# A change to a kernel

A Trainium2 kernel in Tile. Each change is traced through the code before it is run; then its result is given, and at the end why.

## The inputs

From the reference program:

~~~python
D_MODEL = 2048
BATCH = 1
SEQ = 256
DEPTH = 1
DEC_BATCH = 8
DEC_SEQ = 1
PAST_LEN = 256
PAGE_SIZE = 128
N_HEADS = 8
HEAD_DIM = 128
KV_HEADS = 2
HPG = N_HEADS // KV_HEADS
ATTN_DIM = N_HEADS * HEAD_DIM
KV_DIM = KV_HEADS * HEAD_DIM
POOL_DIM = D_MODEL - ATTN_DIM
POOL_WINDOWS = (2, 4, 8, 16)
POOL_GROUPS = len(POOL_WINDOWS)
POOL_GW = POOL_DIM // POOL_GROUPS
POOL_BUF = max(POOL_WINDOWS) - 1
N_BRANCH = 3
PROJ_DIM = ATTN_DIM + 2 * N_BRANCH * KV_DIM + N_BRANCH * N_HEADS + POOL_DIM
ROT_DIM = HEAD_DIM // 4
ROPE_THETA = 500000.0
CMP_LEN = 32
CMP_STRIDE = 16
CMP_HID = HEAD_DIM
SEL_BLOCK = 64
SEL_TOPK = 16
WINDOW = 512
WIN_QBLK = 128
SEL_QBLK = 64
D_FF = 4 * D_MODEL
EPS = 1e-6
SCALE = HEAD_DIM ** -0.5
FORCE_SCORE = 1e4
NEG_INF = -1e30
kernel_name = 'nsa_pool_hybrid_step'
_drawn_inputs = setup_inputs
def setup_inputs(seed: int = 0) -> dict:
    key = jax.random.key(seed)
    ks = jax.random.split(key, 24)
    f32 = jnp.float32
    nrm = lambda k, shape, scale: jax.random.normal(k, shape, f32) * scale
    gain = lambda k: 1.0 + 0.05 * jax.random.normal(k, (DEPTH, D_MODEL), f32)
    n_pages = PAST_LEN // PAGE_SIZE
    n_used = DEC_BATCH * n_pages
    n_phys = n_used + max(1, n_used // 4)
    wb = min(WINDOW, PAST_LEN)
    page_table = jax.random.permutation(ks[5], n_phys)[:n_used].reshape(DEC_BATCH, n_pages).astype(jnp.int32)
    return {
        'x_prompt': nrm(ks[0], (BATCH, SEQ, D_MODEL), 1.0),
        'x_sample': nrm(ks[1], (DEC_BATCH, DEC_SEQ, D_MODEL), 1.0),
        'cache_kv': nrm(ks[2], (DEPTH, n_phys, PAGE_SIZE, 4, KV_HEADS, HEAD_DIM), 1.0),
        'state_win_kv': nrm(ks[3], (DEPTH, DEC_BATCH, wb, 2, KV_HEADS, HEAD_DIM), 1.0),
        'state_pool': nrm(ks[4], (DEPTH, DEC_BATCH, POOL_BUF, POOL_DIM), 1.0),
        'page_table': page_table,
        'norm_mix_pre': gain(ks[6]),
        'w_in': nrm(ks[7], (DEPTH, D_MODEL, PROJ_DIM), D_MODEL ** -0.5),
        'cmp_pos_k': nrm(ks[8], (DEPTH, CMP_LEN, HEAD_DIM), 0.1),
        'cmp_w1_k': nrm(ks[9], (DEPTH, CMP_LEN * HEAD_DIM, CMP_HID), (CMP_LEN * HEAD_DIM) ** -0.5),
        'cmp_w2_k': nrm(ks[10], (DEPTH, CMP_HID, HEAD_DIM), CMP_HID ** -0.5),
        'cmp_pos_v': nrm(ks[11], (DEPTH, CMP_LEN, HEAD_DIM), 0.1),
        'cmp_w1_v': nrm(ks[12], (DEPTH, CMP_LEN * HEAD_DIM, CMP_HID), (CMP_LEN * HEAD_DIM) ** -0.5),
        'cmp_w2_v': nrm(ks[13], (DEPTH, CMP_HID, HEAD_DIM), CMP_HID ** -0.5),
        'pool_w': nrm(ks[14], (DEPTH, POOL_GROUPS, POOL_GW, POOL_GW), POOL_GW ** -0.5),
        'pool_scale': 0.5 + 0.1 * jax.random.normal(ks[15], (DEPTH, POOL_DIM), f32),
        'w_o': nrm(ks[16], (DEPTH, D_MODEL, D_MODEL), D_MODEL ** -0.5),
        'norm_mix_post': gain(ks[17]),
        'norm_mlp_pre': gain(ks[18]),
        'w_up': nrm(ks[19], (DEPTH, D_MODEL, D_FF), D_MODEL ** -0.5),
        'w_down': nrm(ks[20], (DEPTH, D_FF, D_MODEL), D_FF ** -0.5),
        'norm_mlp_post': gain(ks[21]),
    }
def setup_inputs(seed=0):
    import zlib
    import numpy as np
    out = dict(_drawn_inputs(seed))
    spreads = {}
    factors = {'cmp_pos_k': 8.0}
    for name, (base, spread) in spreads.items():
        noise = np.random.default_rng([zlib.crc32(name.encode()), seed]).standard_normal(out[name].shape)
        drawn = base * np.exp(spread * noise) if base else spread * noise
        out[name] = __import__('jax').numpy.asarray(drawn.astype(out[name].dtype))
    for name, factor in factors.items():
        out[name] = (out[name] * factor).astype(out[name].dtype)
    return out
~~~

## The kernel

This version passes the check below. Parts that the changes do not touch are left out, as marked.

~~~python
from contextlib import ExitStack
import numpy as np
import concourse.bass as bass
import concourse.tile as tile
from concourse import mybir
from concourse._compat import with_exitstack
F32 = mybir.dt.float32
F32R = mybir.dt.float32r
I32 = mybir.dt.int32
AF = mybir.ActivationFunctionType
ALU = mybir.AluOpType
AX = mybir.AxisListType
D = 2048
SEQ = 256
NB = 8
T = SEQ + NB
HD = 128
NH = 8
KT = D // 128
# ... lines 20 to 29 left out
FFC = 16
# ... lines 31 to 39 left out
NCST = _n
def _constants():
# ... lines 42 to 57 left out
    tq = np.arange(256).reshape(2, 128)
    ok = (n16[None, None, :] < NCMP) & (16 * n16[None, None, :] + 31 <= tq[:, :, None])
# ... lines 60 to 82 left out
    for i, w in enumerate(POOLW):
# ... lines 84 to 91 left out
def nsa_pool_step(ctx: ExitStack, tc: tile.TileContext, ins, outs):
    nc = tc.nc
    (x_p, x_s, cache, st_win, st_pool, ptab, g_mix_pre, w_in, pos_k, w1_k, w2_k, pos_v, w1_v, w2_v,
     pool_w, pool_sc, w_o, g_mix_post, g_mlp_pre, w_up, w_down, g_mlp_post, cst) = ins
    (y_p, y_s, kv_p, kv_s, win_p, win_s, pool_p, pool_s) = outs
    ctx.enter_context(tc.manual_schedule())
    def pool(stack, name, bufs, side="left", **kw):
        return stack.enter_context(tc.tile_pool(name=name, bufs=bufs, side=side, reuse_waits="tile", **kw))
    PS = bass.MemoryType.PSUM
    const = pool(ctx, "const", 1)
    big = pool(ctx, "big", 1)
    wp = pool(ctx, "wp", 3)
# ... lines 104 to 106 left out
    def pmain():
        return ps_main.tile([128, 512], F32, name="pm", tag="pm")
    def pmisc():
        return ps_misc.tile([128, 512], F32, name="px", tag="px")
    def pacc(tag):
        return ps_acc.tile([128, 512], F32, name="pa", tag=tag)
    cs = const.tile([128, NCST], F32, name="cs")
    def C(name, rows=128):
        o, w = _OFF[name]
        return cs[:rows, o:o + w]
    ident = C("ident")
    zst, tst, hst, ast, mst = ExitStack(), ExitStack(), ExitStack(), ExitStack(), ExitStack()
    zp = pool(zst, "zp", 1, side="right")
    tp = pool(tst, "tp", 2, side="right")
    hp = pool(hst, "hp", 1)
    h_hi = hp.tile([128, KT, T], F32R, name="h_hi")
    h_lo = hp.tile([128, KT, T], F32R, name="h_lo")
    xT = big.tile([128, KT, T], F32, name="xT", tag="X")
    allk = list(range(KT))
    plan, raws, halves = [], {}, {}
# ... lines 127 to 134 stand in the diff
    def dma_to(n):
        while done["dma"] < min(n, len(plan)):
            i = done["dma"]
            src, a, b = plan[i]
            raw = wp.tile([128, 2048], F32, name="raw", tag="raw")
            dst = raw[:, :a * b].rearrange("p (a b) -> p a b", a=a)
            for f in with_x.get(i, [(0, a)]):
                if callable(f):
                    f()
                else:
# ... lines 145 to 180 stand in the diff
        nc.tensor.matmul(out, wl, xh, start=False, stop=last)
# ... lines 182 to 194 stand in the diff
                    prods = [(k, m, p) for k in range(2) for m in range(4) for p in ("hh", "hl", "lh")]
                    if h == 0:
                        prods[:12] = [(0, m, p) for ps_ in (("hh", "lh"), ("hl",)) for m in range(4) for p in ps_]
                for m in range(4):
                    if before:
                        before(2 * ci + h, m)
                    for i in range(6 * m, 6 * m + 6):
                        k, m_, p = prods[i]
                        w, x = wh if p[0] == "h" else wl, xh if p[1] == "h" else xl
                        nc.tensor.matmul(ps[m_][:, :T], w[:, k, m_ * 128:(m_ + 1) * 128], x[:, k0 + 2 * h + k, :],
                                         start=ci == 0 and h == 0 and k == 0 and p == "hh",
                                         stop=ci == n - 1 and h == 1 and k == 1 and p == "lh")
                    end = ci == n - 1 and h == 1
# ... lines 208 to 214 stand in the diff
    clock = {"now": 0, "n": 0, "main": 0}
    waiting = []
    def later(d, fn):
        waiting.append((clock["now"] + d, clock["n"], fn))
        clock["n"] += 1
    def tick():
        clock["now"] += 1
        due = sorted(w for w in waiting if w[0] <= clock["now"])
        waiting[:] = [w for w in waiting if w[0] > clock["now"]]
        for _, _, fn in due:
            fn()
    def flush():
        while waiting:
            tick()
    streams, places = {}, {k: list(v) for k, v in AT.items()}
# ... lines 230 to 234 left out
    def step(n, m):
        for _ in range(m):
            next(streams[n], None)
        del places[n][:m]
    def run(main):
        for _ in main:
            tick()
            for n in streams:
                step(n, sum(p <= clock["main"] for p in places[n]))
            clock["main"] += 1
    def chain(*gens):
        for g_ in gens:
            yield from g_
    z_kvc = lin_plan(w_in, 0, 1024, allk)
    z_kvs = lin_plan(w_in, 0, 1536, allk)
    ck = [chunk(w1_k[0, c * 2048:(c + 1) * 2048, :].rearrange("(k p) f -> p k f", p=128), 16, 128) for c in range(2)]
    z_kvw = lin_plan(w_in, 0, 2048, allk)
    z_u0 = lin_plan(w_in, 0, 2584, allk)
    cv = [chunk(w1_v[0, c * 2048:(c + 1) * 2048, :].rearrange("(k p) f -> p k f", p=128), 16, 128) for c in range(2)]
    z_u1 = lin_plan(w_in, 0, 3096, allk)
    p_0 = chunk(pool_w[0, 0:2].rearrange("c (k p) e -> p (c k) e", p=128), 4, 256)
    z_q0 = lin_plan(w_in, 0, 0, allk)
# ... lines 257 to 267 stand in the diff
    g_rows = tp.tile([72, 128], F32, name="g_rows", tag="g_rows", bufs=1)
    x_pieces = x_p[0].rearrange("(i p) (c f) -> p c i f", p=128, f=512)
    def load_x(c, a=0, b=512):
        nc.sync.dma_start(xr[c // 2][:, c % 2, :, a:b], x_pieces[:, c, :, a:b])
    def g_load(i):
        gv = (g_mix_pre, g_mix_post, g_mlp_pre, g_mlp_post, pool_sc)[i]
        n = 8 if i == 4 else 16
        nc.sync.dma_start(g_rows[16 * i:16 * i + n, :], gv.rearrange("o (k p) -> (o k) p", p=128))
    load_x(0, 0, 256)
    nc.scalar.dma_start(cs[:, :128], cst[:, :128])
    nc.scalar.dma_start(xs_rows, x_s.rearrange("b o (c p) -> (b o c) p", p=128))
    dma_to(3)
    load_x(3)
    pt_i = const.tile([1, 16], I32, name="pt_i")
    pes = [tp.tile([32, 128], F32, name=f"pe{i}", bufs=1) for i in range(2)]
    w2t = [tp.tile([128, 128], F32, name=f"w2t{i}", bufs=1) for i in range(2)]
    def load_rest():
# ... lines 285 to 288 left out
        for t_, src in ((pes[0], pos_k), (pes[1], pos_v), (w2t[0], w2_k), (w2t[1], w2_v)):
            nc.sync.dma_start(t_, src[0])
    ones = const.tile([128, 128], F32, name="ones")
    nc.vector.memset(ones, 1.0)
    def idle_pe(n, bank=pmisc):
        p_ = bank()
        for _ in range(n):
            nc.tensor.matmul(p_[:, 0:128], ones, ones, start=True, stop=True)
    eps = const.tile([128, 1], F32, name="eps")
    nc.vector.memset(eps, EPS)
    warm = const.tile([1, 2], F32, name="warm")
    nc.vector.memset(warm, 1.0)
    nc.scalar.activation(warm[:, 0:1], warm[:, 1:2], AF.Sqrt)
    gains = const.tile([128, 72], F32, name="gains")
    g1, g2, g3, g4, gsc = (gains[:, 0:16], gains[:, 16:32], gains[:, 32:48], gains[:, 48:64], gains[:, 64:72])
    def gain_columns(a, b):
        pg = pacc("pP")
# ... lines 306 to 308 left out
    def x_transposes(j):
        x_banks[j] = [pacc("pP"), pacc("pS")] if j % 2 else [pmisc(), pmisc()]
        for k in range(2):
            for i in range(2):
                kt = 2 * j + k
                c, f = divmod(kt, 4)
                nc.tensor.transpose(x_banks[j][k][:, i * 128:(i + 1) * 128],
                                    xr[c // 2][:, c % 2, i, f * 128:(f + 1) * 128], ident)
    def x_hi(j, k):
        kt = 2 * j + k
        nc.scalar.activation(h_hi[:, kt, 0:SEQ], x_banks[j][k][:, 0:SEQ], AF.Copy, scale=g1[:, kt:kt + 1])
    def x_lo(j, k):
        kt = 2 * j + k
        nc.vector.scalar_tensor_tensor(h_lo[:, kt, 0:SEQ], x_banks[j][k][:, 0:SEQ], g1[:, kt:kt + 1],
                                       h_hi[:, kt, 0:SEQ].bitcast(F32), op0=ALU.mult, op1=ALU.subtract)
    def x_copies(j):
        nc.vector.tensor_copy(xT[:, 2 * j, 0:SEQ], x_banks[j][0][:, 0:SEQ])
        nc.scalar.activation(xT[:, 2 * j + 1, 0:SEQ], x_banks[j][1][:, 0:SEQ], AF.Copy)
# ... lines 327 to 334 left out
    def x_squares(n):
        c, i = divmod(n, 2)
        junk = tp.tile([128, 512], F32, name="sqx", tag="sm", bufs=2)
        nc.scalar.activation(junk, xr[c // 2][:, c % 2, i, :], AF.Square, accum_out=sq_rows[:, i, c:c + 1])
    def sample_squares():
        t_ = tp.tile([128, KT, NB], F32, name="sqt", tag="sm", bufs=2)
        nc.vector.tensor_tensor(t_, xT[:, :, SEQ:T], xT[:, :, SEQ:T], op=ALU.mult)
        nc.vector.tensor_reduce(sq_s, t_.rearrange("p t c -> p c t"), axis=AX.X, op=ALU.add)
    idle_pe(7)
    x_transposes(0)
    pxs = pacc("pS")
    nc.tensor.transpose(pxs[:, :128], xs_rows, ident)
    gain_columns(0, 16)
    idle_pe(2, pmain)
    hs = tp.tile([128, KT, NB], F32, name="hs", tag="hs", bufs=1)
    def sample_parts():
        nc.vector.tensor_copy(xT[:, :, SEQ:T], pxs[:, :128].rearrange("p (t c) -> p c t", t=NB))
        nc.vector.tensor_tensor(hs, xT[:, :, SEQ:T], g1[:, :, None].to_broadcast([128, KT, NB]), op=ALU.mult)
        nc.vector.tensor_copy(h_hi[:, :, SEQ:T], hs)
        nc.vector.tensor_tensor(h_lo[:, :, SEQ:T], hs, h_hi[:, :, SEQ:T].bitcast(F32), op=ALU.subtract)
    sample_parts()
    conv_to(0, mid=[lambda: x_hi(0, 0), lambda: x_hi(0, 1)])
    x_lo(0, 0)
    x_lo(0, 1)
    conv_to(1)
    x_copies(0)
    load_rest()
    rB = const.tile([128, T], F32, name="rB", tag="rB")
    rtok = const.tile([128, 3], F32, name="rtok")
    nrtok = const.tile([128, 3], F32, name="nrtok")
    rv = const.tile([128, 2, 10], F32, name="rv")
    def rstd_of(dst, src):
        n = dst.shape[1]
        a, b = rv[:, 0, :n], rv[:, 1, :n]
        o = 0
        for c in src if isinstance(src, list) else [src]:
            w = slice(o, o + c.shape[1])
            nc.scalar.activation(b[:, w], c, AF.Sqrt, scale=1.0 / D, bias=eps)
            nc.vector.tensor_scalar(a[:, w], c, 1.0 / D, EPS, op0=ALU.mult, op1=ALU.add)
            o = w.stop
        nc.vector.reciprocal(dst, b)
        nc.vector.scalar_tensor_tensor(b, dst, -0.5, dst, op0=ALU.mult, op1=ALU.mult)
        nc.vector.tensor_tensor(b, b, a, op=ALU.mult)
        nc.vector.scalar_tensor_tensor(dst, b, 1.5, dst, op0=ALU.add, op1=ALU.mult)
    def first_norm():
        s2 = tp.tile([128, 3], F32, name="s2t", tag="s2t", bufs=1)
        nc.vector.memset(s2[:, 2:3], 1.0)
        pr2 = pmisc()
        nc.tensor.matmul(pr2[:NB, 0:1], sq_s, ones[:, 0:1], start=True, stop=True)
        nc.vector.tensor_reduce(s2[:, 0:2], sq_rows, axis=AX.X, op=ALU.add)
        nc.vector.tensor_copy(s2[:NB, 2:3], pr2[:NB, 0:1])
        rstd_of(rtok, s2)
# ... lines 387 to 393 left out
        nc.tensor.matmul(pr[:, :T], ones, dg, start=True, stop=True)
        nc.vector.tensor_copy(rB, pr[:, :T])
        gain_columns(16, 72)
        yield
        nc.gpsimd.tensor_tensor(zc[:, 0:2, :], zc[:, 0:2, :], rB[:, None, :].to_broadcast([128, 2, T]), op=ALU.mult)
        nc.gpsimd.tensor_tensor(zc[:, 2:4, :], zc[:, 2:4, :], rB[:, None, :].to_broadcast([128, 2, T]), op=ALU.mult)
# ... lines 400 to 405 left out
    def z_evac(dst):
        def f(m, ps):
            nc.vector.tensor_tensor(dst(m), ps[:, :T], rB, op=ALU.mult)
        return f
    half_swap = list(range(16, 32)) + list(range(16))
    cosb, sinb = C("cos", 32), C("sin", 32)
    def rope(v, sw=None, eng=nc.gpsimd):
        if sw is None:
            sw = tp.tile([128, 2, T], F32, name="sw", tag="sm", bufs=2)[:32]
        nc.vector.stream_shuffle(sw, v, half_swap)
        eng.tensor_tensor(sw, sw, sinb[:, None, :].to_broadcast([32, 2, T]), op=ALU.mult)
        nc.vector.tensor_tensor(v, v, cosb[:, None, :].to_broadcast([32, 2, T]), op=ALU.mult)
        eng.tensor_tensor(v, v, sw, op=ALU.add)
    pages = []
    def load_pages():
        for j in range(16):
            pages.append(nc.sync.value_load(pt_i[0:1, j:j + 1], min_val=0, max_val=cache.shape[1] - 1))
    def page_rows(dst, b, page, slot):
        nc.sync.dma_start(dst, cache[0, bass.ds(pages[2 * b + page], 1), :, slot].rearrange("o p g d -> p (o g d)"))
    gw = tp.tile([128, KT, 32], F32, name="gw", tag="d", bufs=1)
    G = const.tile([128, 3, 24], F32, name="G")
    def gates():
        nc.vector.tensor_tensor(gw, gw, g1[:, :, None].to_broadcast([128, KT, 32]), op=ALU.mult)
        pgt = pmisc()
        for i in range(4):
            for j in range(4):
                nc.tensor.matmul(pgt[32 * j:32 * j + 32, :T], gw[:, 4 * i + j, :], xT[:, 4 * i + j, :],
# ... lines 433 to 438 left out
        for i, (a, n) in enumerate(((0, 128), (128, 128), (256, 8))):
            pz = pmisc()
            nc.tensor.matmul(pz[:n, :24], gT[:, a:a + n], C("sumsel")[:, :24], start=True, stop=True)
            nc.scalar.activation(G[:n, i, :], pz[:n, :24], AF.Exp, scale=nrtok[:n, i:i + 1])
            nc.vector.tensor_scalar(G[:n, i, :], G[:n, i, :], 1.0, None, op0=ALU.add)
# ... lines 444 to 448 left out
    def split(dst_h, dst_l, src):
        nc.scalar.activation(dst_h, src, AF.Copy)
        nc.vector.tensor_tensor(dst_l, src, dst_h.bitcast(F32), op=ALU.subtract)
    def cmp_tiles():
        Rh = big.tile([128, 16, RC], F32R, name="Rh", tag="C0")
        Rl = big.tile([128, 16, RC], F32R, name="Rl", tag="C1")
        return Rh, Rl
    cmp_loaded = ([], [])
    def cmp_load(slot):
        b = len(cmp_loaded[slot])
        if b < NB:
# ... lines 460 to 462 left out
            cmp_loaded[slot].append(rows)
# ... lines 464 to 489 left out
    def cmp_hidden(chunks, Rh, Rl, res):
        ph = pacc("pP")
        for c in range(2):
            for h in range(2):
                hh = 2 * chunks[c] + h
                conv_to(hh + 1)
                wh, wl = halves.pop(hh)
                s = slice(c, c + NCOL)
                for k in range(8):
                    i = 8 * h + k
                    mm3(ph[:, :NCOL], wh[:, k, :], wl[:, k, :], Rh[:, i, s], Rl[:, i, s],
                        c == 0 and i == 0, c == 1 and i == 15)
                    if k == 1:
                        conv_to(hh + 2)
                    if k % 2:
                        yield
        res.append(ph)
    def cmp_out(slot, w2s, ph):
# ... lines 508 to 511 left out
        nc.vector.tensor_scalar(hx, ph[:, :288], pb, None, op0=ALU.add)
        k0 = -2.0 * (2.0 / np.pi) ** 0.5
        nc.gpsimd.tensor_tensor(hu, hx, hx, op=ALU.mult)
        nc.gpsimd.tensor_scalar(hu, hu, 0.044715 * k0, k0, op0=ALU.mult, op1=ALU.add)
# ... lines 516 to 549 left out
    def v_rows():
        tiles = [zvs[:, 0, :], zvs[:, 1, :], zw[:, 2, :], zw[:, 3, :]]
# ... lines 552 to 566 left out
    def k_rows(stage):
        for which in range(2):
            if which == 0:
                tiles = [zc[:, m, :] for m in range(4)]
            else:
                tiles = [kx[:, 0, 16:], kx[:, 1, 16:], zw[:, 0, :], zw[:, 1, :]]
# ... lines 573 to 634 left out
    def pool_map(ch, q):
        for cc in range(2):
            c = 2 * q + cc
            hh = 2 * ch + cc
            conv_to(hh + 1)
            wh, wl = halves.pop(hh)
            dh, dl = dpart[c]
            for e in range(2):
# ... lines 643 to 647 left out
                def evac(j=j, ps=ps):
# ... lines 649 to 655 left out
    def scores(g, i, st):
# ... lines 657 to 663 left out
        st.update(eS=eS, den=den)
# ... lines 665 to 679 left out
        for e, kmat, width, mk in ((eS, kx[:, g, 0:16 + w], 16 + w, mask), (None, zw[:, g, 0:w], w, mask[:, 16:])):
# ... lines 681 to 685 left out
            for h0 in range(0, 4, hb):
                pS = pmisc()
# ... lines 688 to 719 left out
    def values(g, i, st):
# ... lines 721 to 730 left out
        def pv(j, th, tl):
            _, kw, v = parts[j]
# ... lines 733 to 736 left out
        for j, (e, kw, _) in enumerate(parts):
# ... lines 738 to 757 left out
    def sample_attn():
# ... lines 759 to 775 left out
        for _ in range(2):
# ... lines 777 to 784 left out
        nc.tensor.matmul(pw_[:, :24], C("ohb", 8), G[:8, 2, :], start=True, stop=True)
        gr = ap.tile([128, 2, 24], F32, name="gr", tag="gr", bufs=1)
        nc.vector.tensor_tensor(gr[:, 0, :], pw_[:, :24], C("gsel"), op=ALU.mult)
        nc.vector.tensor_tensor(gr[:, 1, :], pw_[:, :24], C("gselc"), op=ALU.mult)
        gs = ap.tile([128, 2], F32, name="gs", tag="gs", bufs=1)
        nc.vector.tensor_reduce(gs, gr, axis=AX.X, op=ALU.add)
# ... lines 791 to 801 left out
        pS = pmisc()
        nc.tensor.matmul(pS[:64, :256], qs, kcS, start=True, stop=True)
        ec = ap.tile([64, 256], F32, name="ec64", tag="es_s", bufs=1)
        nc.vector.tensor_tensor(ec, pS[:64, :256], C("c64", 64), op=ALU.add)
        yield
        yield from soft(ec, 64, 2)
        pS = pacc("pS")
        pend = None
        def score(b, kts):
            for br, kt_ in enumerate(kts):
                for g in range(2):
                    p0 = 32 * (2 * br + g)
                    nc.tensor.matmul(pS[p0:p0 + 32, 0:256], qm[:, g, 32 * b:32 * b + 32],
                                     kt_[:, g * 256:(g + 1) * 256], start=b == 0, stop=b == NB - 1)
        for b in range(NB):
# ... lines 817 to 819 left out
            for br in range(2):
# ... lines 821 to 828 left out
                else:
                    nc.scalar.activation(kt_, pp, AF.Copy)
                kts.append(kt_)
# ... lines 832 to 859 left out
        nc.scalar.activation(es[:, 0:256], pS[:, 0:256], AF.Copy)
        nc.vector.tensor_tensor(es[:, 256:T], pN[:, 0:8], C("smask"), op=ALU.add)
        yield
        yield from soft(es, 128, 0)
# ... lines 864 to 872 left out
        po = pacc("pS")
# ... lines 874 to 898 left out
        nc.tensor.matmul(pf[:, :64], o1, C("sel1"), start=True, stop=False)
        nc.tensor.matmul(pf[:, :64], oc, C("sel2", 64), start=False, stop=True)
        split(cc_hi[:, 0:8, SEQ:T], cc_lo[:, 0:8, SEQ:T], pf[:, :64].rearrange("p (h b) -> p h b", h=8))
# ... lines 902 to 904 left out
        def f(m):
            if m == 0:
                u[q] = tp.tile([128, 4, 16 + T], F32, name="u", tag="u", bufs=1)
                nc.gpsimd.memset(u[q][:, :, 0:16], 0.0)
            return u[q][:, m, 16:16 + T]
# ... lines 910 to 919 left out
    def start_loads():
# ... lines 921 to 924 left out
        for _ in range(5):
# ... lines 926 to 929 left out
    def rope_part(v, sw=None, eng=nc.gpsimd):
        rope(v, sw and sw(), eng)
        yield
    start("loads", start_loads())
    run(linear(z_kvc, h_hi, h_lo, raw_evac, before=z_first, steps=True))
# ... lines 935 to 939 left out
    run(linear(z_kvs, h_hi, h_lo, z_evac(lambda m: kx[:, m, 16:] if m < 2 else zvs[:, m - 2, :])))
# ... lines 941 to 943 left out
    run(cmp_hidden(ck, *R, res))
    R = cmp_tiles()
    for _ in range(5):
# ... lines 947 to 951 left out
    run(linear(z_kvw, h_hi, h_lo, z_evac(lambda m: zw[:, m, :])))
    start("rope_w", rope_part(zw[:32, 0:2, :]))
    start("v_rows", v_rows())
    run(linear(z_u0, h_hi, h_lo, z_evac(u_tile(0))))
    need("rows1", "heads1")
    res = []
    run(cmp_hidden(cv, *R, res))
    cc_hi = big.tile([128, KT, T], F32R, name="cc_hi", tag="C0")
    cc_lo = big.tile([128, KT, T], F32R, name="cc_lo", tag="C1")
    start("out1", cmp_out(1, w2t[1], res[0]))
    start("diff0", pool_diff(u[0], 0))
    run(linear(z_u1, h_hi, h_lo, z_evac(u_tile(1))))
    need("diff0")
    run(pool_map(p_0, 0))
    start("diff1", pool_diff(u[1], 1))
    run(linear(z_q0, h_hi, h_lo, z_evac(lambda m: zq[0][:, m, :])))
    need("diff1")
    run(pool_map(p_1, 1))
    need("rope_s", "out0", "gates", "rope_w", "v_rows", "out1")
    flush()
# ... lines 972 to 983 left out
    run(linear(z_q1, h_hi, h_lo, z_evac(lambda m: zq[1][:, m, :]), early=False))
    hst.close()
    mp = pool(ctx, "mp", 1)
    mT = mp.tile([128, KT, T], F32, name="mT", tag="M")
# ... lines 988 to 992 left out
    def o_first(q):
        def f(m, ps):
            nc.scalar.activation(mT[:, 4 * q + m, :], ps[:, :T], AF.Copy)
        return f
    run(chain(*[linear(o_pool[q], cc_hi, cc_lo, o_first(q), early=False) for q in range(4)]))
    need("values00", "values01", "sample")
    tq = h2p = h2h = h2a = stg = acc0 = acc1 = None
    def o_before(j, m):
        nonlocal tq, h2p, h2h, h2a, stg, acc0, acc1
        if (j, m) != (2, 0):
            return
        need(*streams)
        nc.scalar.activation(warm[:, 0:1], warm[:, 1:2], AF.Sqrt)
        ast.close()
        tq = pool(ctx, "tq", 3)
        h2p = pool(ctx, "h2p", 1)
        h2h = h2p.tile([128, KT, T], F32R, name="h2h")
        h2a = h2p.tile([128, 8, T], F32R, name="h2a")
        stg = h2p.tile([128, 4, 512], F32, name="stg", tag="h2b")
        acc0, acc1 = new_acc("acc0"), new_acc("acc1")
    def new_acc(tag):
        a = tq.tile([128, T], F32, name="acc", tag=tag, bufs=1)
        nc.gpsimd.memset(a, 0.0)
        return a
    def square(src):
        sq = tq.tile([128, T], F32, name="sq", tag="sq", bufs=4)
# ... lines 1019 to 1038 stand in the diff
    def o_evac(q):
        def f(m, ps):
            j = 4 * q + m
            nc.vector.tensor_tensor(mT[:, j, :], mT[:, j, :], ps[:, :T], op=ALU.add)
            if j < KT - 1:
                later(1, lambda: add_square(acc0, mT[:, j, :], j, sqs))
                later(2, lambda: mix_gain(j))
        return f
    def feature_norm(part, bank, b2):
        for i, a in enumerate((0, 128, T - 128)):
            nc.tensor.matmul(bank[:, i:i + 1], part[:, a:a + 128], ones[:, 0:1], start=True, stop=True)
        r = tq.tile([128, 3], F32, name="r", tag="r3")
        rstd_of(r, bank[:, 0:3])
        dg = tq.tile([128, T], F32, name="t_", tag="t_")
        for i in range(3):
            w = 128 if i < 2 else NB
            nc.vector.tensor_scalar(dg[:, i * 128:i * 128 + w], ident[:, 128 - w:], r[:, i:i + 1], None, op0=ALU.mult)
# ... lines 1056 to 1108 stand in the diff
        if k == 8:
# ... lines 1110 to 1131 stand in the diff
    raw_a = []
    m2 = mp.tile([128, KT, T], F32, name="m2", tag="M")
    rB3 = const.tile([128, T], F32, name="rB3", tag="rB")
    def h2_before(j, m):
        if m:
            return
        for k in (2 * j + 2, 2 * j + 3):
            if k < KT:
                h2_lo(k)
# ... lines 1141 to 1149 stand in the diff
            yield
        p2 = pacc("pP")
        yield from feature_norm(acc1, pacc("pS"), p2)
        nc.vector.tensor_copy(rB3, p2[:, :T])
        yield
        for j in range(4):
            t_ = tq.tile([128, T], F32, name="t_", tag="t_")
            nc.vector.tensor_tensor(t_, raw_a[j], rB3, op=ALU.mult)
            a_parts(j, t_)
            yield
    rows = {}
    def y_rows():
        yp = pool(ctx, "yp", 1, side="right")
        rows["y"] = yp.tile([128, 2, D], F32, name="yrow")
        rows["o"] = yp.tile([128, 2, D], F32, name="orow")
        for kt in range(0, KT, 2):
            pp = pmisc()
            for k in range(2):
                for i in range(2):
                    nc.tensor.transpose(pp[:, i * 256 + k * 128:i * 256 + (k + 1) * 128],
                                        xT[:, kt + k, i * 128:(i + 1) * 128], ident)
# ... lines 1171 to 1183 left out
    sqs = []
    LAST = NFC - 1
    def out_row(j):
# ... lines 1187 to 1189 left out
        nc.scalar.activation(rows["o"][:, :, j * 128:(j + 1) * 128],
                             pp[:, :256].rearrange("p (i c) -> p i c", i=2), AF.Copy)
    for fc in range(NFC):
        ah = big.tile([128, FFC, T], F32R, name="ah", tag="C0")
        al = big.tile([128, FFC, T], F32R, name="al", tag="C1")
        def a_evac(q):
            def f(m, ps):
                j = 4 * q + m
                if fc == 0 and q == 0:
                    raw_a.append(rp.tile([128, T], F32, name="ra", tag="ra"))
                    nc.vector.tensor_scalar(raw_a[j], ps[:, :T], 0.0, None, op0=ALU.max)
                    return
                t_ = tq.tile([128, T], F32, name="t_", tag="t_")
                nc.vector.scalar_tensor_tensor(t_, ps[:, :T], 0.0, rB3, op0=ALU.max, op1=ALU.mult)
                a_parts(j, t_)
            return f
        def a_parts(j, t_):
            def parts():
                sq = square(t_)
                nc.scalar.activation(ah[:, j, :], sq, AF.Copy)
                later(1, lambda: nc.vector.tensor_tensor(al[:, j, :], sq, ah[:, j, :].bitcast(F32),
                                                         op=ALU.subtract))
            later(1, parts)
        for q in range(FFC // 4):
            first = fc == 0 and q == 0
            if fc == 0 and q == 1:
                start("norm2", second_norm())
            if fc == 0 and q == 2:
# ... lines 1218 to 1220 left out
            if fc == 1 and q == 0:
                start("shift", shift_rows())
            run(linear(ups[fc][q], h2h, h2l, a_evac(q), before=h2_before if first else None, steps=first, first=first))
        if fc == LAST:
            acc2 = new_acc("acc0")
        def d_evac(q):
            def f(m, ps):
                j = 4 * q + m
                if fc == 0:
                    nc.vector.tensor_copy(m2[:, j, :], ps[:, :T])
                    return
                nc.vector.tensor_tensor(m2[:, j, :], m2[:, j, :], ps[:, :T], op=ALU.add)
                if fc == LAST:
                    def gain():
                        if j == KT - 2:
                            nc.scalar.activation(m2[:, j, :], m2[:, j, :], AF.Copy, scale=g4[:, j:j + 1])
                        else:
                            nc.vector.tensor_scalar(m2[:, j, :], m2[:, j, :], g4[:, j:j + 1], None, op0=ALU.mult)
                        if j < KT - 4:
                            later(4 + 6 * m, lambda: out_row(j))
                    if j < KT - 1:
                        later(1, lambda: add_square(acc2, m2[:, j, :], j, sqs))
                        later(2, gain)
            return f
        for q in range(4):
            run(linear(downs[fc][q], ah, al, d_evac(q)))
    ss = pacc("pP")
    rr = const.tile([128, 10], F32, name="rr")
    last = KT - 1
    sq15 = tq.tile([128, T], F32, name="sq", tag="sq", bufs=4)
    nc.vector.tensor_tensor(sq15, m2[:, last, :], m2[:, last, :], op=ALU.mult)
    parts = [acc2, *sqs, sq15]
    for k, a in enumerate(parts):
        end = k == len(parts) - 1
        nc.tensor.matmul(ss[:, 0:1], a[:, 0:128], ones[:, 0:1], start=k == 0, stop=end, skip_group_check=True)
        nc.tensor.matmul(ss[:, 1:2], a[:, 128:256], ones[:, 0:1], start=False, stop=end, skip_group_check=True)
        nc.tensor.matmul(ss[:, 2:10], ones, a[:, SEQ:T], start=False, stop=end, skip_group_check=True)
    flush()
    nc.vector.tensor_scalar(m2[:, last, :], m2[:, last, :], g4[:, last:KT], None, op0=ALU.mult)
    rstd_of(rr, ss[:, 0:10])
    last_o = [pmain(), pmain()]
    for k in range(4):
        for i in range(2):
            nc.tensor.transpose(last_o[i][:, k * 128:(k + 1) * 128], m2[:, KT - 4 + k, i * 128:(i + 1) * 128], ident)
    for n, (a, b) in enumerate(((0, 512), (512, 1024), (1024, 1536), (1536, 2048))):
        for i in range(2):
            o, y = (rows[n_][:, i, a:b] for n_ in "oy")
            nc.vector.scalar_tensor_tensor(o, o if a < D - 512 else last_o[i], rr[:, i:i + 1], y,
                                           op0=ALU.mult, op1=ALU.add)
            (nc.scalar if i else nc.sync).dma_start(y_p[0, i * 128:(i + 1) * 128, a:b], o)
        if n == 0:
            ts = tq.tile([128, KT, NB], F32, name="ts", tag="so", bufs=2)
            nc.vector.tensor_tensor(ts, m2[:, :, SEQ:T], rr[:, None, 2:10].to_broadcast([128, KT, NB]), op=ALU.mult)
            tt = tq.tile([128, 128], F32, name="tt", tag="t_")
            nc.vector.tensor_tensor(tt.rearrange("p (t c) -> p c t", c=KT), ts, xT[:, :, SEQ:T], op=ALU.add)
            pp = pmisc()
            nc.tensor.transpose(pp[:, :128], tt, ident)
            os_ = tq.tile([128, 128], F32, name="os_", tag="so", bufs=2)
            nc.scalar.activation(os_, pp[:, :128], AF.Copy)
            nc.scalar.dma_start(y_s.rearrange("b o (c p) -> (b o c) p", p=128), os_)
_INS = ['x_prompt', 'x_sample', 'cache_kv', 'state_win_kv', 'state_pool', 'page_table', 'norm_mix_pre', 'w_in',
        'cmp_pos_k', 'cmp_w1_k', 'cmp_w2_k', 'cmp_pos_v', 'cmp_w1_v', 'cmp_w2_v', 'pool_w', 'pool_scale', 'w_o',
        'norm_mix_post', 'norm_mlp_pre', 'w_up', 'w_down', 'norm_mlp_post']
_OUTS = [(1, 256, 2048), (8, 1, 2048), (1, 1, 256, 4, 2, 128), (1, 8, 1, 4, 2, 128), (1, 1, 256, 2, 2, 128),
         (1, 8, 256, 2, 2, 128), (1, 1, 15, 1024), (1, 8, 15, 1024)]
def kernel(**inputs):
    import concourse.bacc as _bacc
    from concourse.bass_utils import run_bass_kernel_spmd as _run
    nc = _bacc.Bacc("TRN2", target_bir_lowering=False, num_devices=1)
    arrays, ins, outs = {}, [], []
    for name in _INS:
        a = np.ascontiguousarray(inputs[name])
        arrays[f"in_{name}"] = a
        ins.append(nc.dram_tensor(f"in_{name}", a.shape, mybir.dt.from_np(a.dtype), kind="ExternalInput").ap())
    arrays["in_const"] = _constants()
    ins.append(nc.dram_tensor("in_const", (128, NCST), F32, kind="ExternalInput").ap())
    for i, shape in enumerate(_OUTS):
        outs.append(nc.dram_tensor(f"out_{i}", shape, F32, kind="ExternalOutput").ap())
# ... lines 1299 to 1302 left out
~~~

## The check

Each version is built for the chip and then run in the instruction-level simulator with its race detector on. The run must end, and the outputs must be finite and agree with the reference within bounds. A version can fail by a data race, a semaphore race, a deadlock, NaN or inf, wrong values, a read of memory that it has not written, or a refusal by the build. The simulator fills memory that was never written with NaN and refuses most reads of bytes that still belong to an earlier tile. Tile gives a tile its slot at its first write; tiles of one tag take their slots in the order in which the code first writes them, while other ready work may be reordered; a deadlock over slots is found when the kernel is built.

## Change 1, to the kernel above

~~~diff
--- before.py
+++ after.py
@@ -127,8 +127,7 @@
     done = {"dma": 0, "conv": 0}
     with_x = {0: [(0, 1), lambda: g_load(0), (1, 2), lambda: load_x(0, 256, 512), (2, 4)],
               **{i: [lambda i=i: load_x(i, 0, 256), (0, 2), lambda i=i: load_x(i, 256, 512), (2, 4)] for i in (1, 2)}}
-    pool_lows = set()
-    more = {"from": 0, "to": 0}
+    ahead_of_turn = {}
     def chunk(src, a, b):
         plan.append((src, a, b))
         return len(plan) - 1
@@ -145,36 +144,37 @@
                     nc.sync.dma_start(dst[:, f[0]:f[1]], src[:, f[0]:f[1]])
             raws[i] = raw
             done["dma"] += 1
-    def conv_to(h, held=None, mid=None):
+    def conv_one(h_, mid=None):
+        i, j = divmod(h_, 2)
+        dma_to(i + 1)
+        _, a, b = plan[i]
+        hw = a * b // 2
+        r = raws[i][:, j * hw:(j + 1) * hw]
+        if h_ in ahead_of_turn:
+            t_, o = ahead_of_turn[h_]
+            wh, wl = t_[:, o:o + hw], t_[:, o + 1024:o + 1024 + hw]
+        else:
+            wh = wp.tile([128, 1024], F32R, name="wh", tag="wh")[:, :hw]
+            wl = wp.tile([128, 1024], F32R, name="wl", tag="wl")[:, :hw]
+        cuts = (0, hw // 2, hw) if h_ < 2 else (0, hw)
+        for a_, b_ in zip(cuts, cuts[1:]):
+            nc.scalar.activation(wh[:, a_:b_], r[:, a_:b_], AF.Copy)
+            nc.vector.tensor_tensor(wl[:, a_:b_], r[:, a_:b_], wh[:, a_:b_].bitcast(F32), op=ALU.subtract)
+            if mid:
+                mid.pop(0)()
+        halves[h_] = (wh.rearrange("p (a b) -> p a b", b=b), wl.rearrange("p (a b) -> p a b", b=b))
+        if j == 1:
+            dma_to(i + 4)
+    def conv_to(h, mid=None):
         while done["conv"] <= min(h, 2 * len(plan) - 1):
-            i, j = divmod(done["conv"], 2)
-            dma_to(i + 1)
-            _, a, b = plan[i]
-            hw = a * b // 2
-            r = raws[i][:, j * hw:(j + 1) * hw]
-            h_ = done["conv"]
-            if more["from"] <= h_ < more["to"]:
-                t_ = more["tiles"][(h_ - more["from"]) // 2]
-                o = 2048 * ((h_ - more["from"]) % 2)
-                wh, wl = t_[:, o:o + hw], t_[:, o + 1024:o + 1024 + hw]
-            else:
-                wh = wp.tile([128, 1024], F32R, name="wh", tag="wh")[:, :hw]
-                wl = wp.tile([128, 1024], F32R, name="wl", tag="wl")[:, :hw]
-            cuts = (0, hw // 2, hw) if h_ < 2 else (0, hw)
-            def low(wl=wl, r=r, wh=wh, a_=0, b_=hw, eng=nc.gpsimd if h_ in pool_lows else nc.vector):
-                eng.tensor_tensor(wl[:, a_:b_], r[:, a_:b_], wh[:, a_:b_].bitcast(F32), op=ALU.subtract)
-            for a_, b_ in zip(cuts, cuts[1:]):
-                nc.scalar.activation(wh[:, a_:b_], r[:, a_:b_], AF.Copy)
-                if held is None:
-                    low(a_=a_, b_=b_)
-                else:
-                    held.append(low)
-                if mid:
-                    mid.pop(0)()
-            halves[done["conv"]] = (wh.rearrange("p (a b) -> p a b", b=b), wl.rearrange("p (a b) -> p a b", b=b))
+            if done["conv"] not in ahead_of_turn:
+                conv_one(done["conv"], mid)
             done["conv"] += 1
-            if j == 1:
-                dma_to(i + 4)
+    def turn(hh, d):
+        while d:
+            hh += 1
+            d -= hh not in ahead_of_turn
+        return hh
     def mm3(out, wh, wl, xh, xl, first, last):
         nc.tensor.matmul(out, wh, xh, start=first, stop=False)
         nc.tensor.matmul(out, wh, xl, start=False, stop=False)
@@ -182,13 +182,13 @@
     def lin_plan(w, row0, col0, order):
         return [(chunk(w[0, row0 + k * 128:row0 + k * 128 + 512, col0:col0 + 512].rearrange("(k p) f -> p k f", p=128),
                        4, 512), k) for k in order[::4]]
-    def linear(chunks, xh, xl, evac, before=None, held=None, early=True, steps=False, first=False):
+    def linear(chunks, xh, xl, evac, before=None, early=True, steps=False, first=False, final=False):
         ps = [pmain() for _ in range(4)]
         n = len(chunks)
         for ci, (c, k0) in enumerate(chunks):
             for h in range(2):
                 hh = 2 * c + h
-                conv_to(hh + 1)
+                conv_to(hh + 1 if first else turn(hh, 1))
                 wh, wl = halves.pop(hh)
                 prods = [(k, m, p) for m in range(4) for k in range(2) for p in ("hh", "hl", "lh")]
                 if steps and ci == 0:
@@ -208,7 +208,8 @@
                     if end and early:
                         evac(m, ps[m])
                     if m == (2 if steps and not first else 0):
-                        conv_to(hh + 2, held if end else None)
+                        if not (end and final):
+                            conv_to(hh + 2 if first else turn(hh, 2))
                     if end and not early:
                         evac(m, ps[m])
                     yield
@@ -257,11 +258,17 @@
     p_1 = chunk(pool_w[0, 2:4].rearrange("c (k p) e -> p (c k) e", p=128), 4, 256)
     z_q1 = lin_plan(w_in, 0, 512, allk)
     o_pool = [lin_plan(w_o, 0, 512 * q, list(range(8, 16))) for q in range(4)]
-    o_attn = [lin_plan(w_o, 0, 512 * q, list(range(8))) for q in range(4)]
+    o_attn, up_first = [], []
+    for q in range(4):
+        if q > 1:
+            up_first += lin_plan(w_up, 0, 0, allk[4 * (q - 2):4 * (q - 2) + 4])
+        o_attn.append(lin_plan(w_o, 0, 512 * q, list(range(8))))
+    up_first += lin_plan(w_up, 0, 0, allk[8:])
     NFC = DFF // 128 // FFC
     ups, downs = [], []
     for fc in range(NFC):
-        ups.append([lin_plan(w_up, 0, fc * FFC * 128 + 512 * q, allk) for q in range(FFC // 4)])
+        ups.append([up_first if fc == q == 0 else lin_plan(w_up, 0, fc * FFC * 128 + 512 * q, allk)
+                    for q in range(FFC // 4)])
         downs.append([lin_plan(w_down, fc * FFC * 128, 512 * q, list(range(FFC))) for q in range(4)])
     xr = [big.tile([128, 2, 2, 512], F32, name=f"xr{i}", tag=f"C{i}") for i in range(2)]
     xs_rows = tp.tile([128, 128], F32, name="xs_rows", tag="hx", bufs=1)
@@ -1019,20 +1026,13 @@
         nc.scalar.activation(sq, src, AF.Square)
         return sq
     def accumulate(a, sq):
-        nc.gpsimd.tensor_tensor(a, a, sq, op=ALU.add)
+        nc.vector.tensor_tensor(a, a, sq, op=ALU.add)
     def add_square(a, src, j, sqs):
         t_ = square(src)
         if j < KT - 3:
             later(1, lambda: accumulate(a, t_))
         else:
             sqs.append(t_)
-    def last_squares(src, sqs):
-        a, b = sqs
-        c = tq.tile([128, T], F32, name="sq", tag="sq", bufs=4)
-        nc.vector.tensor_tensor(a, a, b, op=ALU.add)
-        nc.vector.tensor_tensor(c, src, src, op=ALU.mult)
-        nc.vector.tensor_tensor(a, a, c, op=ALU.add)
-        return a
     sqs = []
     def mix_gain(j):
         nc.scalar.activation(mT[:, j, :], mT[:, j, :], AF.Copy, scale=g2[:, j:j + 1])
@@ -1056,53 +1056,53 @@
         yield
         nc.tensor.matmul(b2[:, :T], ones, dg, start=True, stop=True)
         yield
-    held = []
-    run(chain(*[linear(o_attn[q], cc_hi, cc_lo, o_evac(q), held=held if q == 3 else None,
-                        before=o_before if q == 0 else None) for q in range(4)]))
-    more["from"] = 2 * ups[0][0][0][0] + 2
-    more["to"] = more["from"] + 4
-    more["tiles"] = [big.tile([128, 4096], F32R, name=f"xc{i}", tag=f"C{i}") for i in range(2)]
+    xc = [big.tile([128, 4096], F32R, name=f"xc{i}", tag=f"C{i}") for i in range(2)]
+    for i in range(4):
+        ahead_of_turn[2 * up_first[i // 2][0] + i % 2] = (xc[i // 2], 2048 * (i % 2))
+    def o_ahead(q):
+        def f(j, m):
+            if q == 0:
+                o_before(j, m)
+            elif q < 3 and m == 2 and j in (1, 2):
+                conv_one(2 * up_first[q - 1][0] + j - 1)
+        return f
+    run(chain(*[linear(o_attn[q], cc_hi, cc_lo, o_evac(q), before=o_ahead(q), final=q == 3) for q in range(4)]))
     fill = k_rows(lambda r: stg[:, r, :] if r < 4 else tq.tile([128, 512], F32, name="so", tag="so", bufs=2))
-    cols = [pmain()[:, 0:1] for _ in range(3)]
-    last_sq = last_squares(mT[:, KT - 1, :], sqs)
-    def sums(p, first):
-        for o, a in zip(cols, (0, 128, T - 128)):
-            nc.tensor.matmul(o, p[:, a:a + 128], ones[:, 0:1], start=first, stop=not first)
-    low, = held
-    up0 = 2 * ups[0][0][0][0]
-    pool_lows.update(up0 + i for i in (2,))
+    ss = pmain()
+    def sums(p, first, last):
+        for i, a in enumerate((0, 128, T - 128)):
+            nc.tensor.matmul(ss[:, i:i + 1], p[:, a:a + 128], ones[:, 0:1], start=first and i == 0, stop=last,
+                             skip_group_check=True)
+    sq15 = tq.tile([128, T], F32, name="sq", tag="sq", bufs=4)
+    nc.vector.tensor_tensor(sq15, mT[:, KT - 1, :], mT[:, KT - 1, :], op=ALU.mult)
+    flush()
+    for i, p in enumerate((acc0, *sqs, sq15)):
+        sums(p, i == 0, i == len(sqs) + 1)
+    sqs.clear()
+    r = tq.tile([128, 3], F32, name="r", tag="r3")
+    rstd_of(r, ss[:, 0:3])
     next(fill)
-    sums(acc0, True)
-    flush()
     mix_gain(KT - 1)
-    next(fill)
-    low(b_=512)
-    sums(last_sq, False)
-    r = tq.tile([128, 3], F32, name="r", tag="r3")
-    rstd_of(r, cols)
-    conv_to(more["from"])
     dg = tq.tile([128, T], F32, name="t_", tag="t_")
     for i in range(3):
         w = 128 if i < 2 else NB
         nc.vector.tensor_scalar(dg[:, i * 128:i * 128 + w], ident[:, 128 - w:], r[:, i:i + 1], None, op0=ALU.mult)
     next(fill)
-    next(fill)
-    idle_pe(4, lambda: pacc('pS'))
+    idle_pe(2, lambda: pacc('pS'))
     pr2 = pacc("pP")
     for s in slice(0, 128), slice(128, 256), slice(256, T):
         nc.tensor.matmul(pr2[:, s], ones, dg[:, s], start=True, stop=True)
-    low(a_=512)
-    rB2 = [pr2[:, :T], const.tile([128, T], F32, name="rB2", tag="rB")]
+    rB2 = const.tile([128, T], F32, name="rB2", tag="rB")
     class Halved:
         def __getitem__(self, key):
             _, k, t = key
             return parts2[k // 8][:, k % 8, t]
     parts2, h2l = [h2a], Halved()
-    def h2_x(s):
-        t_ = tq.tile([128, T], F32, name="t_", tag="t_")
-        nc.vector.tensor_tensor(t_, mT[:, s, :], rB2[s > 2], op=ALU.mult)
-        eng = nc.vector if s < 2 else nc.gpsimd
-        eng.tensor_tensor(xT[:, s, :], xT[:, s, :], t_, op=ALU.add)
+    def h2_x(k, n=2):
+        r_ = pr2[:, :T] if k < 2 else rB2
+        t_ = tq.tile([128, 2, T], F32, name="t2", tag="t2", bufs=1)[:, :n]
+        nc.vector.tensor_tensor(t_, mT[:, k:k + n, :], r_[:, None, :].to_broadcast([128, n, T]), op=ALU.mult)
+        nc.vector.tensor_tensor(xT[:, k:k + n, :], xT[:, k:k + n, :], t_, op=ALU.add)
     def h2_hi(k):
         nc.scalar.activation(h2h[:, k, :], xT[:, k, :], AF.Copy, scale=g3[:, k:k + 1])
     def h2_lo(k):
@@ -1110,22 +1110,22 @@
             parts2.append(h2p.tile([128, 8, T], F32R, name="h2b", tag="h2b"))
         nc.vector.scalar_tensor_tensor(h2l[:, k, :], xT[:, k, :], g3[:, k:k + 1],
                                        h2h[:, k, :].bitcast(F32), op0=ALU.mult, op1=ALU.subtract)
-    h2_x(0)
-    h2_x(1)
+    h2_x(0, 1)
     h2_hi(0)
+    h2_x(1, 1)
+    nc.scalar.activation(rB2, pr2[:, :T], AF.Copy)
+    h2_hi(1)
+    next(fill)
+    next(fill)
+    idle_pe(2, lambda: pacc('pS'))
     h2_lo(0)
-    h2_hi(1)
+    h2_lo(1)
     h2_x(2)
+    h2_hi(2)
+    h2_hi(3)
     next(fill)
-    nc.scalar.activation(rB2[1], rB2[0], AF.Copy)
-    h2_lo(1)
-    idle_pe(2, lambda: pacc('pS'))
-    h2_x(3)
-    h2_hi(2)
     next(fill)
-    h2_hi(3)
     h2_x(4)
-    h2_x(5)
     zst.close()
     rst = ExitStack()
     rp = pool(rst, "rp", 4, side="right")
@@ -1141,9 +1141,8 @@
         for k in (2 * j + 4, 2 * j + 5):
             if k < KT:
                 h2_hi(k)
-        for k in (2 * j + 6, 2 * j + 7):
-            if k < KT:
-                h2_x(k)
+        if 2 * j + 6 < KT:
+            h2_x(2 * j + 6)
     def second_norm():
         for k in range(KT):
             accumulate(acc1, square(xT[:, k, :]))
~~~

### Trace

1. Hunks in order.
   - `pool_lows` and `more` become `ahead_of_turn`.
   - `conv_to` is split into `conv_one` (tags `raw`, `wh`, `wl`, or a slice of `xc`), `conv_to` and `turn`. `held` and `low` vanish.
   - `linear` gains `final` and uses `turn` except when `first`.
   - The plan interleaves `up_first` with `o_attn`.
   - `accumulate` moves from GpSimd to VectorE, and `last_squares` goes.
   - `xc` (pool `big`, tags `C0` and `C1`) is created before the `o_attn` run, and `o_ahead` fills it during that run.
   - The sums use one `pmain` bank, columns 0 to 2.
   - `h2_x` works on pairs through a new tag `t2`. `rB2` is one SBUF tile. The order of `next(fill)` and `idle_pe` changes.
   - `h2_before` calls `h2_x` once per pair.

2. Plan numbering, counting chunks from `o_attn[0]` as 0. Chunks 0,1 are q0; 2,3 are q1; 4 is `up_first[0]`; 5,6 are q2; 7 is `up_first[1]`; 8,9 are q3; 10,11 are `up_first[2:4]`. The halves are 0-3, 4-7, 8-9, 10-13, 14-15, 16-19 and 20-23. `ahead_of_turn` holds 8, 9 (in `xc[0]`) and 14, 15 (in `xc[1]`). Each chunk has hw = 1024, so offsets 0 and 2048 with `wl` at +1024 fill 4096 columns exactly, with no overlap.

3. Is every half converted once, before its pop? In q1, `before(j, m)` at m == 2 runs `conv_one(8)` at j = 1 and `conv_one(9)` at j = 2. At hh = 5, `turn(5, 2)` is 7. At hh = 6, `turn(6, 2)` skips 8 and 9 and gives 10, so `conv_to(10)` passes the two ahead halves and converts 10. In q2, 14 and 15 are made likewise, and `turn(12, 2)` is 16. In q3, hh = 18 gives 20, and at hh = 19 `final` suppresses the rest. Then `first` pops 8, 9, 14, 15, and at hh = 20 `conv_to(21)` converts 21. Each half is in `halves` before its pop.

4. Do the three `raw` slots survive the out-of-turn order? Half 10 (chunk 5) is converted before half 9 (chunk 4). After half 7, `dma_to(7)` has issued chunk 6 into the slot of chunk 3, whose reads are already written. After half 9, `dma_to(8)` issues chunk 7 into chunk 4's slot, whose halves 8 and 9 are both read by then. After 11, chunk 8 takes chunk 5's slot. In q2, 13 precedes 14; then 15 gives `dma_to(11)`, putting chunk 10 in chunk 7's slot. Every replaced raw tile has had its last read written, so this ring closes.

5. Where does `xc` live, and who holds that slot? `big = pool(ctx, "big", 1)` gives one slot per tag. The last tiles of `C0` and `C1` are `cc_hi = big.tile(..., tag="C0")` and `cc_lo = big.tile(..., tag="C1")`. `xc[i]` has `tag=f"C{i}"`. Creating it early is harmless in itself, because a slot is given at the first write. So the first write must be placed against the last reads of `cc_hi`.

6. First write of `xc[0]`: `o_ahead(1)` at j = 1, m = 2 calls `conv_one(8)`, which runs `nc.scalar.activation(wh[:, a_:b_], r[:, a_:b_], AF.Copy)` with `wh` a slice of `xc[0]`. The last readers of `cc_hi` are the matmuls of `linear(o_attn[q], cc_hi, cc_lo, ...)` for all four q, reading `x[:, k0 + 2 * h + k, :]`. At that moment q1 still has the rest of half 5 and halves 6 and 7 to run, and q2 and q3 have not begun. Each of those reads `cc_hi` rows 0 to 7. Slot `C0` is therefore not free until the last matmul of half 19.

7. Could the wait be satisfied anyway? The activation on half 8 cannot start until `cc_hi` is released, hence until the q3 matmuls finish. Those matmuls need `wh` of halves 10 to 13 and 16 to 19. Each is produced by an `nc.scalar.activation` that the code writes after `conv_one(8)` (half 10 is made at j = 2, m = 0). The Trainium skill's PSUM page says the ScalarE queue is strict FIFO, and the kernel runs under `tc.manual_schedule()`, so those conversions stand behind the blocked one. ScalarE waits for TensorE's last `cc_hi` read, and TensorE waits for ScalarE's later `wh` writes. That is a cycle.

8. Could any printed line break the cycle by moving the reads to another tile? `cc_hi` and `cc_lo` are named once, before `out1`, and passed unchanged to `o_pool` and `o_attn`. Rows 0 to 7 and 8 to 15 are in one tile, so finishing `o_pool` frees nothing separately. In the version before, the `more["tiles"]` were created and first written after the whole `o_attn` run. That ordering was what freed the slot, and it has gone. `xc[1]` repeats the conflict with `cc_lo` in q2.

9. Space: `xc` is 4096 × 4 = 16384 B and `cc_hi` is 16 × 264 × 4 = 16896 B, so the slot does not grow. `t2` adds 2112 B to `tq`. The total cannot be formed from the printed lines.

10. The one-bank sums: `start` is true only for `acc0`, column 0, which clears the bits over the whole bank on all four quadrants. Columns 1 and 2 then find clear bits and overwrite, and later products add. The operands are `acc0`, squares 13 and 14, and `sq15`; squares 0 to 12 are in `acc0` after `flush()`. The sum is complete, and `rstd_of(r, ss[:, 0:3])` reads one PSUM tensor per instruction.

11. The later hunks. `h2_x` covers 0, 1, (2,3), (4,5), then 2j + 6 for j = 0 to 4, ending with (14,15). `h2_hi` handles 2j + 4, whose `h2_x` came earlier. `rB2` is copied from `pr2` before `h2_x(2)` reads it. `next(fill)` is called six times in both versions. VectorE is legal for `accumulate`. Values close here.

12. Weighing: the only fault found is the slot cycle on `C0`, repeated on `C1`, which holds in the written order that `tc.manual_schedule()` keeps, since the conversions behind `conv_one(8)` feed readers of the old tile. It should be met while the kernel is built, ahead of any simulated value. A stale or overwritten read is less likely, because the write waits for the slot instead of going through. The forecast is a deadlock over slots.

Verdict before the run: it deadlocks (chance of passing: 4 in 100).

### Result

The version deadlocked.

~~~text
DeadlockException: Deadlock detected!
Tile acc_12063 (needed by I-12064, InstMemset from kernel.py::1022) is waiting for a slot of tag 'acc0' of pool 'tq' (bufs=1); all of that tag's slots are held by acc_4239.
Tile xc0_4121 (needed by I-4371, InstActivation from kernel.py::161) is waiting for a slot of tag 'C0' of pool 'big' (bufs=1); all of that tag's slots are held by cc_hi_1955.
Tile raw_4403 (needed by I-4404, InstDMACopy from kernel.py::144) is waiting for a slot of tag 'raw' (without tag= or offset=, a tile's tag is its name) of pool 'wp' (bufs=3); all of that tag's slots are held by raw_4202, raw_4282, raw_4363.
If the tiles on a line above must be live at the same time, raise bufs= for their tag or give some of them another tag.
  line 1298, in kernel: with tile.TileContext(nc) as tc:
~~~

## Trying a fix

Steps 6 and 7 found it: `xc0_4121`, first written at I-4371, waits for `C0`, held by `cc_hi_1955`. `raw_4403` (slots held by `raw_4202`, `raw_4282`, `raw_4363`) and `acc_12063` (`acc0` held by `acc_4239`) are waits standing behind that block. The repair must place early halves in columns already dead.

~~~diff
--- before.py
+++ after.py
@@ -261,8 +261,8 @@
     o_attn, up_first = [], []
     for q in range(4):
-        if q > 1:
-            up_first += lin_plan(w_up, 0, 0, allk[4 * (q - 2):4 * (q - 2) + 4])
+        if q == 2:
+            up_first += lin_plan(w_up, 0, 0, allk[:4])
         o_attn.append(lin_plan(w_o, 0, 512 * q, list(range(8))))
-    up_first += lin_plan(w_up, 0, 0, allk[8:])
+    up_first += lin_plan(w_up, 0, 0, allk[4:])
     NFC = DFF // 128 // FFC
     ups, downs = [], []
@@ -1057,13 +1057,14 @@
         nc.tensor.matmul(b2[:, :T], ones, dg, start=True, stop=True)
         yield
-    xc = [big.tile([128, 4096], F32R, name=f"xc{i}", tag=f"C{i}") for i in range(2)]
-    for i in range(4):
-        ahead_of_turn[2 * up_first[i // 2][0] + i % 2] = (xc[i // 2], 2048 * (i % 2))
+    def spare(t_, k):
+        return t_[:, k:k + 8, :].rearrange("p k t -> p (k t)"), 0
+    for i, t_ in enumerate((cc_hi, cc_lo)):
+        ahead_of_turn[2 * up_first[0][0] + i] = spare(t_, 8)
     def o_ahead(q):
         def f(j, m):
             if q == 0:
                 o_before(j, m)
-            elif q < 3 and m == 2 and j in (1, 2):
-                conv_one(2 * up_first[q - 1][0] + j - 1)
+            elif q == 1 and m == 2 and j in (1, 2):
+                conv_one(2 * up_first[0][0] + j - 1)
         return f
     run(chain(*[linear(o_attn[q], cc_hi, cc_lo, o_evac(q), before=o_ahead(q), final=q == 3) for q in range(4)]))
@@ -1090,4 +1091,8 @@
     next(fill)
     idle_pe(2, lambda: pacc('pS'))
+    for i, t_ in enumerate((cc_hi, cc_lo)):
+        h_ = 2 * up_first[1][0] + 1 + i
+        ahead_of_turn[h_] = spare(t_, 0)
+        conv_one(h_)
     pr2 = pacc("pP")
     for s in slice(0, 128), slice(128, 256), slice(256, T):
~~~

After `o_pool`, rows 8 to 15 of `cc_hi` and `cc_lo` are dead: 2112 columns each, against 2048 per half. Halves 8 and 9 go there without a new slot. Under the new plan 18 uses `wh` and `wl`; 19 and 20 take rows 0 to 7 after the `o_attn` run. The `raw` order still closes. Risks are a left-out reader of those rows, the unknown space total with `t2`, and a hidden later fault; passing seems more likely. Chance of passing: 77 in 100.

The patched version passed the check.

The pass confirms that writing inside `cc_hi` and `cc_lo` removes the slot wait; the patched version was not run on a chip. It cures the fault, and with it the same conflict on `C1`. It gives up part of the change: `up_first[1]` no longer stands inside `o_attn`, and halves 19 and 20 are converted only after that run. That no left-out line reads rows 8 to 15 was assumed. No hunk was tested alone.

## Why change 1 failed

The rule is that a tile of a one-slot tag cannot be first written until every access of the present holder is done. It comes from the first-write rule and `big = pool(ctx, "big", 1)`. Before the change, order protected these lines: `more["tiles"]` was created and written after the whole `o_attn` run, so every `cc_hi` and `cc_lo` read already stood ahead of the write.

On a chip. The build stops while the instructions are being ordered, so no program exists and nothing reaches a chip.

The trace in hindsight. Steps 6 and 7 decided it, and both hold. The message confirms step 5's holder. Its `raw` line does not upset step 4, whose replaced tiles all have their last read written; the wait is likely the chunk 7 load, behind half 9. Step 8's conflict of `xc[1]` with `cc_lo` is not named in the message, and the patched version has no `xc`. Step 8's remark that finishing `o_pool` frees nothing holds for the slot; inside the tile those rows can still be rewritten, which the patched version does. Step 9 left the space total open; the patched version, with `t2`, built. Steps 10 and 11 concern sums and `h2_x` calls that the patch leaves alone, and the pass bears out their values.

To carry over. When a change moves work earlier into a tile that shares a single-slot tag, find its first write and list the reads of the present holder still to come. If any of those reads depends on that write being done, for example through an instruction placed after it on the same engine in a manual schedule, the slot wait closes a cycle. Bytes of the holder that nobody reads again can be rewritten in place without a slot.
